# A change to a kernel

A Trainium2 kernel in raw Bass. Each change is traced through the code before it is run; then its result is given, and at the end why.

## The inputs

From the reference program:

~~~python
D_MODEL = 1024
BATCH = 1
SEQ = 2048
DEPTH = 2
DEC_BATCH = 1
DEC_SEQ = 32
PAST_LEN = 2048
CHUNK = 64
Q_BLOCK = 128
HEAD_DIM = 64
D_MIX = D_MODEL
A_WIDTH = D_MIX // 2
A_HEADS = A_WIDTH // HEAD_DIM
A_KV_HEADS = A_HEADS // 4
A_GROUP = A_HEADS // A_KV_HEADS
IDX_HEADS = A_HEADS
IDX_DIM = HEAD_DIM
IDX_W_SCALE = (IDX_HEADS * IDX_DIM) ** -0.5
TOPK_MAX = 256
B_WIDTH = D_MIX // 4
B_HEADS = B_WIDTH // HEAD_DIM
C_WIDTH = D_MIX // 4
C_HEADS = C_WIDTH // HEAD_DIM
ROPE_THETA = 10000.0
EPS = 1e-6
_SIZES = (A_WIDTH, A_KV_HEADS * HEAD_DIM, A_KV_HEADS * HEAD_DIM, A_WIDTH,
          IDX_HEADS * IDX_DIM, IDX_DIM, IDX_HEADS,
          B_WIDTH, B_WIDTH, B_WIDTH, B_WIDTH,
          C_WIDTH, C_WIDTH, C_WIDTH, C_WIDTH)
SPLIT_IDX = tuple(int(s) for s in np.cumsum(_SIZES)[:-1])
N_IN = int(sum(_SIZES))
kernel_name = 'hymba_dsa_hgrn2_retention_stream_step'
_drawn_inputs = setup_inputs
def setup_inputs(seed: int = 0) -> dict:
    key = jax.random.key(seed)
    ks = jax.random.split(key, 16)
    nrm = jax.random.normal
    f32 = jnp.float32
    return {
        'x_prompt': nrm(ks[0], (BATCH, SEQ, D_MODEL), f32),
        'x_sample': nrm(ks[1], (DEC_BATCH, DEC_SEQ, D_MODEL), f32),
        'cache_k': nrm(ks[2], (DEPTH, DEC_BATCH, PAST_LEN, A_KV_HEADS, HEAD_DIM), f32),
        'cache_v': nrm(ks[3], (DEPTH, DEC_BATCH, PAST_LEN, A_KV_HEADS, HEAD_DIM), f32),
        'cache_idx_k': nrm(ks[4], (DEPTH, DEC_BATCH, PAST_LEN, IDX_DIM), f32),
        'state_hgrn': 0.5 * nrm(ks[5], (DEPTH, DEC_BATCH, B_HEADS, HEAD_DIM, HEAD_DIM), f32),
        'state_ret': 4.0 * nrm(ks[6], (DEPTH, DEC_BATCH, C_HEADS, HEAD_DIM, HEAD_DIM), f32),
        'norm_g': 1.0 + 0.02 * nrm(ks[7], (DEPTH, D_MODEL), f32),
        'w_in': nrm(ks[8], (DEPTH, D_MODEL, N_IN), f32) * (D_MODEL ** -0.5),
        'q_norm_g': 1.0 + 0.02 * nrm(ks[9], (DEPTH, HEAD_DIM), f32),
        'k_norm_g': 1.0 + 0.02 * nrm(ks[10], (DEPTH, HEAD_DIM), f32),
        'hgrn_lb_logits': 0.5 * nrm(ks[11], (DEPTH, B_WIDTH), f32),
        'hgrn_norm_g': 1.0 + 0.02 * nrm(ks[12], (DEPTH, HEAD_DIM), f32),
        'ret_norm_g': 1.0 + 0.02 * nrm(ks[13], (DEPTH, HEAD_DIM), f32),
        'w_out': nrm(ks[14], (DEPTH, D_MIX, D_MODEL), f32) * (D_MIX ** -0.5),
    }
def setup_inputs(seed=0):
    import zlib
    import numpy as np
    out = dict(_drawn_inputs(seed))
    spreads = {}
    factors = {'q_norm_g': 27.395, 'hgrn_norm_g': 7.044, 'ret_norm_g': 6.365}
    for name, (base, spread) in spreads.items():
        noise = np.random.default_rng([zlib.crc32(name.encode()), seed]).standard_normal(out[name].shape)
        drawn = base * np.exp(spread * noise) if base else spread * noise
        out[name] = __import__('jax').numpy.asarray(drawn.astype(out[name].dtype))
    for name, factor in factors.items():
        out[name] = (out[name] * factor).astype(out[name].dtype)
    return out
~~~

## The kernel

This version passes the check below. Parts that the changes do not touch are left out, as marked.

~~~python
from contextlib import ExitStack
import numpy as np
import concourse.bass as bass
from concourse import mybir
F32 = mybir.dt.float32
BF16 = mybir.dt.bfloat16
F16 = mybir.dt.float16
I32 = mybir.dt.int32
ALU = mybir.AluOpType
ACT = mybir.ActivationFunctionType
AX_X = mybir.AxisListType.X
P = 128
HD = 64
HALF = HD // 2
CHUNK = 64
A_HEADS, KV_HEADS = 8, 2
GRP = A_HEADS // KV_HEADS
EPS = 1e-6
IDX_W_SCALE = (A_HEADS * HD) ** -0.5
WIN = 32
NIT = 24
# ... lines 22 to 24 left out
UNSCALE = 1.0 / W_SCALE
W_STAGES = 4
MASKED = 30000.0
GROUPS = [("bqf", 512), ("big", 512), ("cqk", 512), ("cvg", 512), ("iq", 512), ("kvi", 328), ("aq", 512), ("ag", 512)]
GI = {n: i for i, (n, _) in enumerate(GROUPS)}
GOFF = {n: sum(w for _, w in GROUPS[:i]) for i, (n, _) in enumerate(GROUPS)}
# ... lines 31 to 36 stand in the diff
class Steps:
    def __init__(self, eng, sem, base=0):
        self.eng, self.sem, self.base, self.n = eng, sem, base, 0
    def __call__(self, ins):
        self.n += 1
        ins.then_inc(self.sem, 1)
        self.eng.wait_ge(self.sem, self.base + self.n)
def build(nc, xin, cache_k, cache_v, cache_i, st_h, st_r, norm_g, w_in, q_g, k_g, lb_logits, h_g, r_g, w_out,
          c_rope, c_ident, c_causal, c_dmat, c_lrow, c_ksc, c_gt, c_bmask, c_pow,
          xs, k_p, v_p, ik_p, hg_p, rt_p, k_s, v_s, ik_s, hg_s, rt_s):
    DEPTH, D = w_in.shape[0], w_out.shape[3]
    DC = D // P
    SEQ = k_p.shape[1]
    TS = k_s.shape[1]
    PAST = cache_k.shape[2]
    NB = SEQ // P
    NPB = PAST // P
    K_P, K_S = min(256, SEQ // 4), min(256, (PAST + TS) // 4)
    NBLK = NB + 1
    def scratch(name, shape, dt=F32):
        return nc.dram_tensor(name, shape, dt, kind="Internal").ap()
# ... lines 58 to 60 left out
    def rows(b):
        return (b * P, P) if b < NB else (SEQ, TS)
    def recurrent_half(l, sem):
        with ExitStack() as ctx:
            def sb(name, shape, dt=F32):
                return ctx.enter_context(nc.sbuf_tensor(name, shape, dt))
# ... lines 67 to 89 left out
            k2T, k2, elast = sb("k2T", [P, 2, P]), sb("k2", [P, 2, P]), sb("elast", [P, 2])
# ... lines 91 to 111 left out
            def ps(name):
                return ctx.enter_context(nc.psum_tensor(name, [P, 512], F32))
            PJ = [ps(f"PJ{i}") for i in range(PJ_BANKS)]
            TR = [ps("TR0"), ps("TR1")]
            ATT, OU = ps("ATT"), ps("OU")
# ... lines 117 to 142 left out
            def weights(g, c, half):
                n0, wd = DC * GOFF[GROUPS[g][0]] + c * GROUPS[g][1], GROUPS[g][1]
# ... lines 145 to 154 left out
            def _(sp):
                def load_x(b):
                    r0, T = rows(b)
                    sp.dma_start(x[0:T, :], xs[l, r0:r0 + T, :]).then_inc(x_in, 16)
# ... lines 159 to 498 left out
                    def step(ins, done=None, value=None):
                        if done is not None:
                            ins.then_inc(done, 1)
                            dve.wait_ge(done, value)
                            return
                        n[0] += 1
                        ins.then_inc(dve_step, 1)
                        dve.wait_ge(dve_step, base + n[0])
# ... lines 507 to 679 left out
    def attention_half(l, sem):
        with ExitStack() as ctx:
            def sb(name, shape, dt=F32):
                return ctx.enter_context(nc.sbuf_tensor(name, shape, dt))
# ... lines 684 to 687 left out
            va = [sb("va_p", [P, NB, 2, HD + 1]), sb("va_s", [P, NPB + 1, 2, HD + 1])]
# ... lines 689 to 692 left out
            WMAX = max(SEQ, LS)
            sc = [sb("sc0", [P, WMAX]), sb("sc1", [P, WMAX])]
            rl = sb("rl", [P, 3, 512])
            mneg = [sb(f"mneg{i}", [P, WMAX], BF16) for i in range(3)]
# ... lines 697 to 702 left out
            pt = sb("pt", [P, 3, 512])
            oT = sb("oT", [P, 2, 512])
            yTh, yTl = sb("yTh", [P, DC, P], F16), sb("yTl", [P, DC, P], F16)
            on, rs = sb("on", [P, 512]), sb("rs", [P, 8])
            mxt, mx = sb("mxt", [P, 8, 5]), sb("mx", [P, 8])
            md = sb("md", [P, 2, 8, P], BF16)
# ... lines 709 to 722 stand in the diff
            def keys_of(j):
                b = seq[j]
                return (0, (b + 1) * P, K_P) if b < NB else (1, PAST + TS, K_S)
            def searched(j):
                _, W, K = keys_of(j)
                return W > K
            def tiles(W):
                return [(c, min(512, W - c)) for c in range(0, W, 512)]
            def key_blocks(W):
                return [(c, min(P, W - c)) for c in range(0, W, P)]
            def nth(j):
                return sum(searched(i) for i in range(j))
            def nth_of_parity(j):
                return sum(searched(i) for i in range(j % 2, j, 2))
            def idx_tiles(j):
                if not searched(j):
                    return []
                ts = tiles(keys_of(j)[1])
                return [(h, c0, wd, len(ts[g:g + 2])) for g in range(0, len(ts), 2) for h in range(8) for c0, wd in ts[g:g + 2]]
# ... lines 742 to 748 stand in the diff
                return len(idx_tiles(j))
            def n_qk(j):
                return len(max_tiles(j))
            def n_main(j):
                return len(steps(j))
            items = [("p", n) for n in range(3)] + [("w", n) for n in range(DC // 2)] + [("s", n) for n in range(3)]
            W_ITEM, S_ITEM = 3, 3 + DC // 2
            def pair_of(i):
                kind, n = items[i]
                if kind == "w":
                    return (stg[i % 2][:, 0:2 * D].rearrange("p (c n) -> p c n", c=2), wo[0][:, 2 * n:2 * n + 2, :],
                            wo[1][:, 2 * n:2 * n + 2, :], W_SCALE)
                c = "ps".index(kind)
                return stg[i % 2][:, 0:(SEQ, LS)[c]], keys[c][n][0][:], keys[c][n][1][:], 1.0
            N_DMA = {("p", 0): 2, ("p", 1): 2, ("p", 2): 1, ("s", 0): 4, ("s", 1): 4, ("s", 2): 3}
            def staged(i):
# ... lines 765 to 833 stand in the diff
                def go(d, src, name):
                    sp.dma_start(d, src).then_inc(s[name], 16)
# ... lines 836 to 869 stand in the diff
                        sp.wait_ge(*paired(i - 2))
                    if kind == "w":
                        go(buf[:, 0:2 * D], w_out[l, :, 2 * n:2 * n + 2, :], name)
                        return
                    dst = buf[:, 0:SEQ] if kind == "p" else buf[:, PAST:LS]
                    cols = slice(0, SEQ) if kind == "p" else slice(SEQ, SEQ + TS)
                    if n == 2:
                        go(dst, ikT_d[:, cols], name)
                    else:
# ... lines 879 to 913 stand in the diff
            def _(pe):
                mm = nc.tensor.matmul
                key_pairs_seen = []
                def key_pair(c, n):
                    if (c, n) not in key_pairs_seen:
                        key_pairs_seen.append((c, n))
# ... lines 920 to 932 stand in the diff
                    h, _, c0, wd = max_tiles(j)[k]
                    if k == 0:
                        pe.wait_ge(s[f"b_q{j % 3}"], 16 * (j // 3 + 1))
                    key_pair(c, h // GRP)
                    mm(take_bank("qk", j, k)[0:T, 0:wd], q16[:, j % 3, h * T:(h + 1) * T], keys[c][h // GRP][0][:, c0:c0 + wd],
                       start=True, stop=True).then_inc(s["qk_ok"], 1)
                def indexer(j, k):
                    c = keys_of(j)[0]
                    T = queries(j)
                    h, c0, wd, _ = idx_tiles(j)[k]
# ... lines 943 to 948 left out
                    mm(ps[0:T, 0:wd], q, keys[c][2][1][:, c0:c0 + wd], start=False, stop=True).then_inc(s["idx_ok"], 1)
                def logits_by_key(j, i):
                    c = keys_of(j)[0]
                    T = queries(j)
                    k0, kw, kv = steps(j)[i]
                    n = before(j, n_main) + i + 1
                    if i == 0:
                        pe.wait_ge(s["md_ok"], j + 1)
                        pe.wait_ge(s["mneg_ok"], j + 1)
# ... lines 958 to 966 left out
                def values(j, i):
                    c = keys_of(j)[0]
                    T = queries(j)
                    k0, kw, kv = steps(j)[i]
                    n = before(j, n_main) + i + 1
                    if j == 0 and i == 0:
# ... lines 973 to 982 stand in the diff
                    pe.wait_ge(s["oT_ok"], 2 * j + kv + 1)
                    if kv == 0:
                        if j >= 1:
                            pe.wait_ge(s["res_ok"], 2 * j)
                    else:
                        pe.wait_ge(s["on_ok"], 2 * j + 1)
                    for p in range(4):
                        last = nc.tensor.transpose(X[0:T, p * P:p * P + HD + 1],
                                                   oT[0:HD + 1, kv, p * T:(p + 1) * T], ident[0:HD + 1, 0:HD + 1])
                    last.then_inc(s["oX_ok"], 1)
                def y_turn(j, half):
                    T = queries(j)
                    if half == 0:
                        pe.wait_ge(s["on_ok"], 2 * j + 2)
                    else:
                        pe.wait_ge(s["yTl_ok"], 2 * j + 1)
                    for c in range(4):
                        last = nc.tensor.transpose(X[:, c * P:c * P + T],
                                                   yt[0:T, j % 2, (4 * half + c) * P:(4 * half + c + 1) * P], ident[0:T, 0:T])
                    last.then_inc(s["yX_ok"], 1)
                def project(j, half):
                    T = queries(j)
                    if half == 0:
                        pe.wait_ge(s["yTl_ok"], 2 * j + 2)
                    else:
                        pe.wait_ge(s["res_ok"], 2 * j + 1)
                    if j == 0 and half == 0:
                        pe.wait_ge(s["lo_ok"], S_ITEM)
                    cols = slice(half * 512, (half + 1) * 512)
                    for c in range(DC):
                        mm(X[0:T, :], yTh[:, c, 0:T], wo[0][:, c, cols], start=(c == 0), stop=False)
                        mm(X[0:T, :], yTh[:, c, 0:T], wo[1][:, c, cols], start=False, stop=False)
                        last = mm(X[0:T, :], yTl[:, c, 0:T], wo[0][:, c, cols], start=False, stop=(c == DC - 1))
                    last.then_inc(s["op_ok"], 1)
# ... lines 1017 to 1029 stand in the diff
                def relu(j, k):
                    T = queries(j)
                    wd = idx_tiles(j)[k][2]
                    n = before(j, n_idx) + k + 1
                    act.wait_ge(s["idx_ok"], n)
                    if n > 3:
                        act.wait_ge(s["acc_ok"], n - 3)
                    A(rl[0:T, (n - 1) % 3, 0:wd], ax_bank("idx", j, k)[0:T, 0:wd], ACT.Relu).then_inc(s["relu_ok"], 1)
                def exponential(j, i):
                    T = queries(j)
                    kw = steps(j)[i][1]
                    n = before(j, n_main) + i + 1
                    act.wait_ge(s["qkt_ok"], n)
                    if n > 3:
                        act.wait_ge(s["pv_ok"], n - 3)
                    A(pt[0:kw, (n - 1) % 3, 0:4 * T], LG[(n - 1) % 3][0:kw, 0:4 * T], ACT.Exp,
                      scale=HD ** -0.5).then_inc(s["exp_ok"], 1)
                def out_copy(j, kv):
# ... lines 1048 to 1055 stand in the diff
                    A(signs[0:T, 0:W], sc[j % 2][0:T, 0:W], ACT.Sign, scale=-1.0, bias=small[j % 2]["mid"][0:T, :],
                      accum_out=small[j % 2]["cnta"][0:T, :]).then_inc(s["cnt_ok"], 1)
                def y_high(j, half):
                    T = queries(j)
                    act.wait_ge(s["yX_ok"], 2 * j + half + 1)
                    if j >= 1 and half == 0:
# ... lines 1062 to 1076 stand in the diff
                G.memset(va[0][:, :, :, HD:HD + 1], 2.0 * W_SCALE)
                G.memset(va[1][:, :, :, HD:HD + 1], 2.0 * W_SCALE)
                G.memset(onesb[:], 1.0)
                for i in range(4):
                    last = G.tensor_copy(identb[:, i, :], ident[:])
                last.then_inc(s["b_prep"], 1)
                def pair(n, _):
                    i = S_ITEM + n
                    pool.wait_ge(*staged(i))
                    src, hi, lo, _ = pair_of(i)
                    G.tensor_copy(hi, src).then_inc(s["pair_hi"], 1)
                    pool.wait_ge(s["pair_hi"], n + 1)
                    G.tensor_tensor(lo, src, hi, ALU.subtract).then_inc(s["pair_ok"], 1)
                def max_diagonal(j, _):
                    T = queries(j)
                    pool.wait_ge(s["mx_ok"], j + 1)
                    if j >= 2:
                        pool.wait_ge(s["qkt_ok"], before(j - 1, n_main))
                    G.tensor_tensor(md[0:T, j % 2, :, 0:T], identb[0:T, 0, 0:T].unsqueeze(1).broadcast_to([T, 8, T]),
                                    mx[0:T, :].unsqueeze(2).broadcast_to([T, 8, T]), ALU.mult).then_inc(s["md_ok"], 1)
                def bisect(j, i):
                    _, W, K = keys_of(j)
                    T = queries(j)
                    v = {n: t[0:T, :] for n, t in small[j % 2].items()}
                    n = NIT * nth(j) + i + 1
                    pool.wait_ge(s["cnt_ok"], n)
                    G.tensor_scalar(v["dlt"], v["cnta"], float(W - 2 * K), stp[0:T, j % 2, i:i + 1],
                                    ALU.is_le, ALU.mult).then_inc(s["dlt_ok"], 1)
                    pool.wait_ge(s["dlt_ok"], n)
# ... lines 1106 to 1125 stand in the diff
                    n = before(j, n_qk) + k + 1
                    if k == 0 and j >= 1:
                        dve.wait_ge(s["mx_ok"], j)
                    dve.wait_ge(s["qk_ok"], n)
                    if n > 2:
                        dve.wait_ge(s["max_ok"], n - 2)
                    V.tensor_tensor_reduce(out=junk[0:T, n % 2, 0:wd], in0=ax_bank("qk", j, k)[0:T, 0:wd],
                                           in1=mneg[j % 3][0:T, c0:c0 + wd], scale=1.0, scalar=-3e38, op0=ALU.add, op1=ALU.max,
                                           accum_out=mxt[0:T, h, i:i + 1]).then_inc(s["max_ok"], 1)
                def maxima(j, _):
                    T = queries(j)
                    nt = len(tiles(keys_of(j)[1]))
                    dve.wait_ge(s["max_ok"], before(j + 1, n_qk))
                    if j >= 1:
                        dve.wait_ge(s["md_ok"], j)
                    step(V.tensor_reduce(mx[0:T, :], mxt[0:T, :, 0:nt], AX_X, ALU.max))
                    V.tensor_scalar(mx[0:T, :], mx[0:T, :], -1.0, None, ALU.mult).then_inc(s["mx_ok"], 1)
                def normalise(j, kv):
                    T = queries(j)
                    x3 = X[0:T, :].rearrange("p (h d) -> p h d", h=4)
                    dve.wait_ge(s["oX_ok"], 2 * j + kv + 1)
# ... lines 1147 to 1156 left out
                    V.tensor_tensor(yt[0:T, j % 2, 0:512], yt[0:T, j % 2, 0:512], on[0:T, :], ALU.mult).then_inc(s["on_ok"], 1)
                def y_low(j, half):
# ... lines 1159 to 1162 left out
                def residual(j, half):
# ... lines 1164 to 1169 left out
                def accumulate(j, k):
                    T = queries(j)
                    h, c0, wd, back = idx_tiles(j)[k]
# ... lines 1173 to 1178 left out
                    if h == 0:
                        V.tensor_scalar(o, src, w1, None, ALU.mult).then_inc(s["acc_ok"], 1)
                    else:
                        dve.wait_ge(s["acc_ok"], n - back)
                        V.scalar_tensor_tensor(out=o, in0=src, scalar=w1, in1=o, op0=ALU.mult,
                                               op1=ALU.add).then_inc(s["acc_ok"], 1)
                def bracket(j, _):
                    W, T = keys_of(j)[1], queries(j)
                    v = {n: t[0:T, :] for n, t in small[j % 2].items()}
                    dve.wait_ge(s["acc_ok"], before(j + 1, n_idx))
                    if nth(j) == 0:
                        dve.wait_ge(s["b_const"], 16)
                    step(V.tensor_reduce(v["rng"], sc[j % 2][0:T, 0:W], AX_X, ALU.max, apply_absolute_value=True))
                    step(V.tensor_scalar(v["rng"], v["rng"], 1e-30, 2.0, ALU.max, ALU.mult))
                    step(V.tensor_scalar(v["rng"].bitcast(I32), v["rng"].bitcast(I32), 0x7F800000, None, ALU.bitwise_and))
                    step(V.tensor_scalar(stp[0:T, j % 2, :], pw[0:T, :], v["rng"], None, ALU.mult))
# ... lines 1195 to 1231 stand in the diff
        ident = whole.enter_context(nc.sbuf_tensor("ident", [P, P], F32))
        oml = whole.enter_context(nc.sbuf_tensor("oml", [P, DEPTH, 2], F32))
        lbt = whole.enter_context(nc.sbuf_tensor("lbt", [P, DEPTH, 2], F32))
        copied, lb_in, lb_step, lb_exp = sem("copied"), sem("lb_in"), sem("lb_step"), sem("lb_exp")
        with ExitStack() as ctx:
# ... lines 1237 to 1240 left out
            def _(sp):
# ... lines 1242 to 1247 left out
            def _(act):
# ... lines 1249 to 1251 left out
            def _(dve):
# ... lines 1253 to 1275 left out
        with nc.Fori(0, DEPTH) as l:
            recurrent_half(l, layer_sem)
            attention_half(l, layer_sem)
            with nc.Block() as block:
                @block.gpsimd
                def _(pool):
# ... lines 1282 to 1305 left out
    for v, T in enumerate((P, ts)):
# ... lines 1307 to 1312 left out
def column_order():
    sizes = [("aq", 512), ("ak", 128), ("av", 128), ("ag", 512), ("iq", 512), ("ik", 64), ("iw", 8), ("bq", 256),
             ("bf", 256), ("bi", 256), ("bg", 256), ("cq", 256), ("ck", 256), ("cv", 256), ("cg", 256)]
    at, cols = 0, {}
    for n, wd in sizes:
# ... lines 1318 to 1322 left out
    parts = {"bqf": "bq bf", "big": "bi bg", "cqk": "cq ck", "cvg": "cv cg", "iq": "iq", "kvi": "ak av ik iw",
             "aq": "aq", "ag": "ag"}
    return np.concatenate([cols[c] for n, _ in GROUPS for c in parts[n].split()])
def kernel(x_prompt, x_sample, cache_k, cache_v, cache_idx_k, state_hgrn, state_ret, norm_g, w_in, q_norm_g,
# ... lines 1327 to 1333 left out
    seq, ts, past = xp.shape[1], xsm.shape[1], ck.shape[2]
# ... lines 1335 to 1349 left out
    for i, a in enumerate(ins):
        a = np.ascontiguousarray(a)
        arrays[f"in_{i}"] = a
        args.append(nc.dram_tensor(f"in_{i}", a.shape, mybir.dt.from_np(a.dtype), kind="ExternalInput").ap())
    for i, shape in enumerate(outs):
        args.append(nc.dram_tensor(f"out_{i}", shape, F32, kind="ExternalOutput").ap())
# ... lines 1356 to 1362 left out
~~~

## The check

Each version is built for the chip and then run in the instruction-level simulator with its race detector on. The run must end, and the outputs must be finite and agree with the reference within bounds. A version can fail by a data race, a semaphore race, a deadlock, NaN or inf, wrong values, a read of memory that it has not written, or a refusal by the build. The simulator fills memory that was never written with NaN and refuses most reads of bytes that still belong to an earlier tile.

## Change 1, to the kernel above

~~~diff
--- before.py
+++ after.py
@@ -31,6 +31,7 @@
 N_IN = sum(w for _, w in GROUPS)
 NG = len(GROUPS)
 PJ_BANKS = 4
+AX_BANKS = 3
 ACT_G = {"bqf": 1, "big": 2, "cvg": 3, "aq": 4, "ag": 5}
 DVE_G = {"big": 1, "cqk": 2, "cvg": 3, "iq": 4, "kvi": 5, "aq": 6, "ag": 7}
 DVE_STEPS = 49
@@ -709,14 +710,14 @@
             small = [{n: sb(f"{n}{i}", [P, 1]) for n in "rng mid cnta dlt lo hi chi need".split()} for i in range(2)]
             stp = sb("stp", [P, 2, NIT + 1])
             LG = [ctx.enter_context(nc.psum_tensor(f"LG{i}", [P, 512], F32)) for i in range(3)]
-            AX = [ctx.enter_context(nc.psum_tensor(f"AX{i}", [P, 512], F32)) for i in range(2)]
-            PV = [ctx.enter_context(nc.psum_tensor(f"PV{i}", [P, 512], F32)) for i in range(2)]
+            AX = [ctx.enter_context(nc.psum_tensor(f"AX{i}", [P, 512], F32)) for i in range(AX_BANKS)]
+            PV = ctx.enter_context(nc.psum_tensor("PV", [P, 512], F32))
             X = ctx.enter_context(nc.psum_tensor("X", [P, 512], F32))
             names = ("stg_in0 stg_in1 hi_ok lo_ok pair_ok b_vp b_vs b_const b_prep b_iq0 b_iq1 b_iw0 b_iw1 b_q0 b_q1 b_q2 "
                      "b_y0 b_y1 b_x0 b_x1 b_st0 b_st1 idx_ok relu_ok acc_ok qk_ok max_ok qkt_ok exp_ok pv_ok oT_ok oX_ok "
                      "on_ok yX_ok yTh_ok yTl_ok op_ok res_ok md_ok mx_ok mneg_ok pair_hi mid_ok cnt_ok dlt_ok b_step")
             s = {n: sem(n) for n in names.split()}
-            SAMPLE_AT = min(8, NB)
+            SAMPLE_AT = min(12, NB)
             seq = list(range(SAMPLE_AT)) + [NB] + list(range(SAMPLE_AT, NB))
             def queries(j):
                 return rows(seq[j])[1]
@@ -742,7 +743,7 @@
             def max_tiles(j):
                 return [(h, i, c0, wd) for i, (c0, wd) in enumerate(tiles(keys_of(j)[1])) for h in range(8)]
             def steps(j):
-                return [(k0, kw, kv) for k0, kw in key_blocks(keys_of(j)[1]) for kv in range(2)]
+                return [(k0, kw, kv) for kv in range(2) for k0, kw in key_blocks(keys_of(j)[1])]
             def before(j, f):
                 return sum(f(i) for i in range(j))
             def n_idx(j):
@@ -765,69 +766,129 @@
                 return s[f"stg_in{i % 2}"], 16 * sum(N_DMA.get(items[j], 1) for j in range(i % 2, i + 1, 2))
             def paired(i):
                 return (s["lo_ok"], i + 1) if i < S_ITEM else (s["pair_ok"], i - S_ITEM + 1)
-            def slots():
-                tasks, banks = [], []
-                def at(when, kind, j, k=0):
-                    tasks.append((when, kind, j, k))
-                def spread(t0, t1, n):
-                    return [t0 + (t1 - t0) * (i + 0.5) / n for i in range(n)]
-                for t in range(-3, NBLK + 1):
-                    if 0 <= t < NBLK:
-                        n = n_main(t)
-                        back = n_main(t - 1) if t else 2
-                        for i in range(n):
-                            lead = max(t - 0.22 + 0.01 * i, t - (2 - i) / back) if i < 2 else t + (i - 1) / n - 1e-4
-                            at(lead, "logits", t, i)
-                            at(max(lead + 1e-5, t + (i - 0.5) / n), "exp", t, i)
-                            at(t + (i + 1) / n - 5e-5, "values", t, i)
-                        for kv in range(2):
-                            at(t + (n - 1 + kv) / n - 4e-5, "out_copy", t, kv)
-                    if 0 <= t - 1 < NBLK:
-                        for k, f in enumerate((0.04, 0.12)):
-                            at(t + f, "out_turn", t - 1, k)
-                            at(t + f + 0.04, "normalise", t - 1, k)
-                        for k, f in enumerate((0.24, 0.34)):
-                            at(t + f, "y_turn", t - 1, k)
-                            at(t + f + 0.03, "y_high", t - 1, k)
-                            at(t + f + 0.06, "y_low", t - 1, k)
-                        for k, f in enumerate((0.46, 0.62)):
-                            at(t + f, "project", t - 1, k)
-                            at(t + f + 0.08, "residual", t - 1, k)
-                    if 0 <= t + 1 < NBLK:
-                        for k, f in enumerate(spread(t + 0.01, t + 0.66, n_qk(t + 1))):
-                            banks.append((f, "qk", t + 1, k))
-                        at(t + 0.73, "max", t + 1)
-                        at(t + 0.74, "max_diagonal", t + 1)
-                    if 0 <= t + 2 < NBLK:
-                        if searched(t + 2):
-                            for i, f in enumerate(spread(t + 0.0, t + 0.88, NIT)):
-                                at(f, "count", t + 2, i)
-                                at(f + 1e-6, "bisect", t + 2, i)
-                        at(t + 0.93, "mask", t + 2)
-                    if 0 <= t + 3 < NBLK and searched(t + 3):
-                        for k, f in enumerate(spread(t + 0.03, t + 0.84, n_idx(t + 3))):
-                            banks.append((f, "idx", t + 3, k))
-                        at(t + 0.95, "bracket", t + 3)
-                for n in range(DC // 2):
-                    at(-0.9 + 0.2 * n, "w_high", n)
-                    at(-0.85 + 0.2 * n, "w_low", n)
-                for n in range(3):
-                    at(1.9 + n, "pair", n)
-                banks.sort()
-                for u, (f, kind, j, k) in enumerate(banks):
-                    f1 = min(f + 0.05, banks[u + 1][0] + 2e-6) if u + 1 < len(banks) else f + 0.05
-                    f2 = min(f + 0.08, banks[u + 2][0] + 4e-6) if u + 2 < len(banks) else f + 0.08
-                    at(f, kind, j, k)
-                    if kind == "qk":
-                        at(f1, "running_max", j, k)
+            def plan():
+                heads = {e: {} for e in ("SP", "PE", "ACT", "POOL", "DVE")}
+                def job(eng, kind, j, k, cost, wish, *needs):
+                    heads[eng].setdefault(kind, []).append(((kind, j, k), cost, wish, needs))
+                def spread(t0, t1, i, n):
+                    return t0 + (t1 - t0) * (i + 0.5) / n
+                for n, (kind, _) in enumerate(items):
+                    free = [] if n < 2 else [("pair", n - 2 - S_ITEM, 0) if n - 2 >= S_ITEM else ("low_half", n - 2, 0)]
+                    job("SP", "load_item", n, 0, 200, -3 + n / 100 if n < S_ITEM else 1.2 + n, *free)
+                    if n < S_ITEM:
+                        job("ACT", "high_half", n, 0, 1900, -3 + n if n < W_ITEM else 0.2 + 0.1 * n, ("load_item", n, 0))
+                        job("DVE", "low_half", n, 0, 2400, -3 + n if n < W_ITEM else 0.2 + 0.1 * n, ("high_half", n, 0))
                     else:
-                        at(f1, "relu", j, k)
-                        at(f2, "accumulate", j, k)
-                return sorted(tasks), [b[1:] for b in banks]
-            timetable, ax_uses = slots()
+                        job("POOL", "pair", n - S_ITEM, 0, 8000, 2.0 + n, ("load_item", n, 0))
+                job("SP", "load_v", 0, 0, 200, -1.5)
+                job("SP", "load_v", 1, 0, 200, 0.5)
+                uses_bank = {}
+                main, relus = [], []
+                for j in range(NBLK):
+                    T, W = queries(j), keys_of(j)[1]
+                    c = keys_of(j)[0]
+                    key2 = [("low_half", 2, 0)] if c == 0 else [("pair", 2, 0)]
+                    def key(kv):
+                        return ("low_half", kv, 0) if c == 0 else ("pair", kv, 0)
+                    old = [i for i in range(j) if searched(i)]
+                    job("SP", "load_q", j, 0, 100, j - 2, *([("logits", j - 3, n_main(j - 3) - 1)] if j >= 3 else []))
+                    job("SP", "load_y", j, 0, 100, j - 0.6, *([("y_turn", j - 2, 1)] if j >= 2 else []))
+                    job("SP", "load_x", j, 0, 100, j - 0.5, *([("store", j - 2, 0)] if j >= 2 else []))
+                    job("SP", "store", j, 0, 100, j + 1.8, ("residual", j, 1))
+                    if searched(j):
+                        n = n_idx(j)
+                        two = [("accumulate", j - 2, n_idx(j - 2) - 1)] if j >= 2 and searched(j - 2) else []
+                        job("SP", "load_idx", j, 0, 200, j - 4, *two)
+                        first = [("mask", old[-2], 3)] if len(old) >= 2 and old[-2] == j - 2 else []
+                        for k, (h, c0, wd, _) in enumerate(idx_tiles(j)):
+                            wish = spread(j - 2.97, j - 2.17, k, n)
+                            job("PE", "idx", j, k, 0.88 * wd + 8, wish, ("load_idx", j, 0), *key2)
+                            uses_bank["idx", j, k] = ("relu", j, k)
+                            job("ACT", "relu", j, k, 0.833 * wd + 60, wish + 0.02, ("idx", j, k),
+                                *([("accumulate",) + relus[-3]] if len(relus) >= 3 else []))
+                            relus.append((j, k))
+                            job("DVE", "accumulate", j, k, 1.04 * wd + (240 if h else 70), wish + 0.03, ("relu", j, k), *first)
+                        job("DVE", "bracket", j, 0, 1.04 * W + 1100, j - 2.05, ("accumulate", j, n - 1))
+                        for i in range(NIT):
+                            wish = spread(j - 2.0, j - 1.12, i, NIT)
+                            job("ACT", "count", j, i, 0.833 * W + 300, wish, ("bisect", j, i - 1) if i else ("bracket", j, 0))
+                            job("POOL", "bisect", j, i, 750, wish + 1e-6, ("count", j, i))
+                        done = [("bisect", j, NIT - 1)]
+                        parts = (0.55 * W + 650, 1.04 * W + 400, 2.15 * W + 100, 2.15 * W + 180)
+                    else:
+                        done, parts = [], (60, 60, 60, 300)
+                    for i, cost in enumerate(parts):
+                        job("DVE", "mask", j, i, cost, j - 1.07 + 0.001 * i, *done,
+                            *([("logits", j - 3, n_main(j - 3) - 1)] if j >= 3 else []))
+                    n = n_qk(j)
+                    for k, (h, i, c0, wd) in enumerate(max_tiles(j)):
+                        wish = spread(j - 0.99, j - 0.34, k, n)
+                        job("PE", "qk", j, k, 0.44 * wd + 4, wish, ("load_q", j, 0), ("mask", j, 2), key(h // GRP))
+                        uses_bank["qk", j, k] = ("running_max", j, k)
+                        job("DVE", "running_max", j, k, 1.04 * wd + 100, wish + 0.02, ("qk", j, k), ("mask", j, 3),
+                            *([("max", j - 1, 0)] if j else []))
+                    job("DVE", "max", j, 0, 500, j - 0.27, ("running_max", j, n - 1), *([("max_diagonal", j - 1, 0)] if j else []))
+                    job("POOL", "max_diagonal", j, 0, 2000, j - 0.26, ("max", j, 0),
+                        *([("logits", j - 2, n_main(j - 2) - 1)] if j >= 2 else []))
+                    n = n_main(j)
+                    for i, (k0, kw, kv) in enumerate(steps(j)):
+                        wish = j + (i - 1) / n if i > 1 else j - 0.02 + 0.01 * i
+                        job("PE", "logits", j, i, 7.0 * T + 20, wish, ("max_diagonal", j, 0), key(kv),
+                            *([("exp",) + main[-3]] if len(main) >= 3 else []))
+                        job("ACT", "exp", j, i, 3.33 * T + 60, wish + 1e-5, ("logits", j, i),
+                            *([("values",) + main[-3]] if len(main) >= 3 else []))
+                        before_first = [("out_copy", j - (kv == 0), 1 - kv)] if k0 == 0 and (j or kv) else []
+                        job("PE", "values", j, i, 7.0 * T + 60, j + (i + 1) / n, ("exp", j, i), ("load_v", c, 0), *before_first)
+                        main.append((j, i))
+                    for kv in range(2):
+                        job("ACT", "out_copy", j, kv, 3.33 * T + 60, j + 0.5 * (kv + 1), ("values", j, (kv + 1) * n // 2 - 1),
+                            *([("out_turn", j - 1, kv)] if j else []))
+                        job("PE", "out_turn", j, kv, 450, j + 1.04 + 0.08 * kv, ("out_copy", j, kv),
+                            *([("normalise", j, 0)] if kv else [("residual", j - 1, 1)] if j else []))
+                        job("DVE", "normalise", j, kv, 620 + 560 * kv, j + 1.08 + 0.08 * kv, ("out_turn", j, kv), ("load_y", j, 0))
+                    for h in range(2):
+                        job("PE", "y_turn", j, h, 8.0 * T + 100, j + 1.24 + 0.1 * h, ("y_low", j, 0) if h else ("normalise", j, 1))
+                        job("ACT", "y_high", j, h, 3.33 * T + 60, j + 1.27 + 0.1 * h, ("y_turn", j, h),
+                            *([("project", j - 1, 1)] if j else []))
+                        job("DVE", "y_low", j, h, 4.16 * T + 160, j + 1.3 + 0.1 * h, ("y_high", j, h))
+                    for h in range(2):
+                        job("PE", "project", j, h, 5300, j + 1.46 + 0.16 * h, ("residual", j, 0) if h else ("y_low", j, 1),
+                            ("low_half", S_ITEM - 1, 0))
+                        job("DVE", "residual", j, h, 720, j + 1.54 + 0.16 * h, ("project", j, h), ("load_x", j, 0))
+                lag = {"SP": 5000, "PE": 250, "ACT": 180, "POOL": 200, "DVE": 120}
+                seen, clock, order, banks = {}, dict.fromkeys(heads, 0.0), {e: [] for e in heads}, []
+                at = {(e, kind): 0 for e in heads for kind in heads[e]}
+                while True:
+                    best = None
+                    for e in heads:
+                        pick = None
+                        for kind, jobs in heads[e].items():
+                            if at[e, kind] == len(jobs):
+                                continue
+                            name, cost, wish, needs = jobs[at[e, kind]]
+                            if name in uses_bank and len(banks) >= AX_BANKS:
+                                needs = needs + (uses_bank[banks[-AX_BANKS]],)
+                            if all(x in seen for x in needs):
+                                start = max([clock[e]] + [seen[x] for x in needs])
+                                if pick is None or (start, wish) < pick[:2]:
+                                    pick = (start, wish, kind, name, cost)
+                        if pick and (best is None or pick[0] < best[1][0]):
+                            best = (e, pick)
+                    if best is None:
+                        break
+                    e, (start, _, kind, name, cost) = best
+                    at[e, kind] += 1
+                    clock[e] = start + cost
+                    seen[name] = clock[e] + lag[e]
+                    order[e].append(name)
+                    if name in uses_bank:
+                        banks.append(name)
+                assert all(at[e, kind] == len(heads[e][kind]) for e, kind in at), [heads[e][kind][at[e, kind]] for e, kind in at if at[e, kind] < len(heads[e][kind])]
+                return order, banks
+            order, ax_uses = plan()
             ax_of = {use: u for u, use in enumerate(ax_uses)}
             def ax_bank(kind, j, k):
-                return AX[ax_of[kind, j, k] % 2]
+                return AX[ax_of[kind, j, k] % AX_BANKS]
             block = ctx.enter_context(nc.Block())
             @block.sync
             def _(sp):
@@ -836,34 +897,40 @@
                 def twice(dst, src, name):
                     go(dst[0:HD], src, name)
                     go(dst[HD:P], src, name)
-                def load_idx(j):
-                    if not searched(j):
-                        return
+                def load_idx(j, _):
                     T = queries(j)
                     if j >= 2 and searched(j - 2):
                         sp.wait_ge(s["idx_ok"], before(j - 1, n_idx))
+                        sp.wait_ge(s["acc_ok"], before(j - 1, n_idx))
                     go(iq16[:, j % 2, 0:8 * T], iq16_d[seq[j], :, 0:8 * T], f"b_iq{j % 2}")
-                    if j >= 2 and searched(j - 2):
-                        sp.wait_ge(s["acc_ok"], before(j - 1, n_idx))
                     go(iw[0:T, j % 2, :], iw_d[seq[j], 0:T, :], f"b_iw{j % 2}")
-                def load_q(j):
+                def load_q(j, _):
                     T = queries(j)
                     if j >= 3:
                         sp.wait_ge(s["qkt_ok"], before(j - 2, n_main))
                     go(q16[:, j % 3, 0:8 * T], q16_d[seq[j], :, 0:8 * T], f"b_q{j % 3}")
-                def load_yx(j):
-                    r0, T = rows(seq[j])
+                def load_y(j, _):
+                    T = queries(j)
                     if j >= 2:
                         sp.wait_ge(s["yX_ok"], 2 * (j - 1))
                     go(yt[0:T, j % 2, :], y_d[seq[j], 0:T, :], f"b_y{j % 2}")
+                def load_x(j, _):
+                    r0, T = rows(seq[j])
                     if j >= 2:
                         sp.wait_ge(s[f"b_st{j % 2}"], 16 * (j // 2))
                     go(xr[0:T, j % 2, :], xs[l, r0:r0 + T, :], f"b_x{j % 2}")
-                def store(j):
+                def store(j, _):
                     r0, T = rows(seq[j])
                     sp.wait_ge(s["res_ok"], 2 * j + 2)
                     go(xs[l + 1, r0:r0 + T, :], xr[0:T, j % 2, :], f"b_st{j % 2}")
-                def load_item(i):
+                def load_v(c, _):
+                    for h in range(2):
+                        if c == 0:
+                            go(va[0][:, :, h, 0:HD], v_p[l, :, h * HD:(h + 1) * HD].rearrange("(b p) d -> p b d", p=P), "b_vp")
+                        else:
+                            go(va[1][:, 0:NPB, h, 0:HD], cache_v[l, :, :, h * HD:(h + 1) * HD], "b_vs")
+                            go(va[1][0:TS, NPB, h, 0:HD], v_s[l, :, h * HD:(h + 1) * HD], "b_vs")
+                def load_item(i, _):
                     kind, n = items[i]
                     name, buf = f"stg_in{i % 2}", stg[i % 2]
                     if i >= 2:
@@ -879,35 +946,11 @@
                         twice(dst, kT_d[n * HD:(n + 1) * HD, cols], name)
                     if kind == "s":
                         twice(buf[:, 0:PAST], cache_i[l, :, :] if n == 2 else cache_k[l, n * HD:(n + 1) * HD, :], name)
-                load_item(0)
-                load_item(1)
-                load_q(0)
-                for j in range(4):
-                    load_idx(j)
-                load_item(2)
+                does = {"load_idx": load_idx, "load_q": load_q, "load_y": load_y, "load_x": load_x, "store": store,
+                        "load_v": load_v, "load_item": load_item}
                 go(pw[:], c_pow[:, :], "b_const")
-                load_q(1)
-                for i in range(3, 6):
-                    load_item(i)
-                for h in range(2):
-                    go(va[0][:, :, h, 0:HD], v_p[l, :, h * HD:(h + 1) * HD].rearrange("(b p) d -> p b d", p=P), "b_vp")
-                load_yx(0)
-                load_item(6)
-                load_yx(1)
-                load_q(2)
-                for h in range(2):
-                    go(va[1][:, 0:NPB, h, 0:HD], cache_v[l, :, :, h * HD:(h + 1) * HD], "b_vs")
-                    go(va[1][0:TS, NPB, h, 0:HD], v_s[l, :, h * HD:(h + 1) * HD], "b_vs")
-                for j in range(1, NBLK + 1):
-                    if j + 3 < NBLK:
-                        load_idx(j + 3)
-                    if j <= 3:
-                        load_item(S_ITEM + j - 1)
-                    if 3 <= j + 2 < NBLK:
-                        load_q(j + 2)
-                    store(j - 1)
-                    if j + 1 < NBLK:
-                        load_yx(j + 1)
+                for kind, j, k in order["SP"]:
+                    does[kind](j, k)
                 sp.wait_ge(s["b_st0"], 16 * ((NBLK + 1) // 2))
                 sp.wait_ge(s["b_st1"], 16 * (NBLK // 2))
             @block.tensor
@@ -920,13 +963,13 @@
                         pe.wait_ge(*paired(items.index(("ps"[c], n))))
                 def take_bank(kind, j, k):
                     u = ax_of[kind, j, k]
-                    if u >= 2:
-                        kind2, j2, k2 = ax_uses[u - 2]
+                    if u >= AX_BANKS:
+                        kind2, j2, k2 = ax_uses[u - AX_BANKS]
                         if kind2 == "qk":
                             pe.wait_ge(s["max_ok"], before(j2, n_qk) + k2 + 1)
                         else:
                             pe.wait_ge(s["relu_ok"], before(j2, n_idx) + k2 + 1)
-                    return AX[u % 2]
+                    return AX[u % AX_BANKS]
                 def logits_by_query(j, k):
                     c = keys_of(j)[0]
                     T = queries(j)
@@ -973,10 +1016,10 @@
                         pe.wait_ge(s["b_vp"], 32)
                     if seq[j] == NB and i == 0:
                         pe.wait_ge(s["b_vs"], 64)
-                    if j >= 1 and k0 == 0:
-                        pe.wait_ge(s["oT_ok"], 2 * (j - 1) + kv + 1)
+                    if k0 == 0 and (j or kv):
+                        pe.wait_ge(s["oT_ok"], 2 * j + kv)
                     pe.wait_ge(s["exp_ok"], n)
-                    mm(PV[kv][0:HD + 1, 0:4 * T], va[c][0:kw, k0 // P, kv, :], pt[0:kw, (n - 1) % 3, 0:4 * T],
+                    mm(PV[0:HD + 1, 0:4 * T], va[c][0:kw, k0 // P, kv, :], pt[0:kw, (n - 1) % 3, 0:4 * T],
                        start=(k0 == 0), stop=(k0 + kw == keys_of(j)[1])).then_inc(s["pv_ok"], 1)
                 def out_turn(j, kv):
                     T = queries(j)
@@ -1017,13 +1060,12 @@
                 does = {"qk": logits_by_query, "idx": indexer, "logits": logits_by_key, "values": values,
                         "out_turn": out_turn, "y_turn": y_turn, "project": project}
                 pe.wait_ge(s["b_prep"], 1)
-                for _, kind, j, k in timetable:
-                    if kind in does:
-                        does[kind](j, k)
+                for kind, j, k in order["PE"]:
+                    does[kind](j, k)
             @block.scalar
             def _(act):
                 A = nc.scalar.activation
-                def high_half(i):
+                def high_half(i, _):
                     act.wait_ge(*staged(i))
                     src, hi, _, scale = pair_of(i)
                     A(hi, src, ACT.Copy, scale=scale).then_inc(s["hi_ok"], 1)
@@ -1048,8 +1090,8 @@
                     T = queries(j)
                     if j >= 1:
                         act.wait_ge(s["oX_ok"], 2 * (j - 1) + kv + 1)
-                    act.wait_ge(s["pv_ok"], before(j + 1, n_main) - 1 + kv)
-                    A(oT[0:HD + 1, kv, 0:4 * T], PV[kv][0:HD + 1, 0:4 * T], ACT.Copy).then_inc(s["oT_ok"], 1)
+                    act.wait_ge(s["pv_ok"], before(j, n_main) + (kv + 1) * n_main(j) // 2)
+                    A(oT[0:HD + 1, kv, 0:4 * T], PV[0:HD + 1, 0:4 * T], ACT.Copy).then_inc(s["oT_ok"], 1)
                 def count(j, i):
                     W, T = keys_of(j)[1], queries(j)
                     act.wait_ge(s["mid_ok"], (NIT + 1) * nth(j) + i + 1)
@@ -1062,15 +1104,10 @@
                         act.wait_ge(s["op_ok"], 2 * j)
                     A(yTh[:, 4 * half:4 * half + 4, 0:T], X[:].rearrange("p (c t) -> p c t", c=4)[:, :, 0:T],
                       ACT.Copy).then_inc(s["yTh_ok"], 1)
-                def w_high(n, _):
-                    high_half(W_ITEM + n)
                 does = {"relu": relu, "exp": exponential, "out_copy": out_copy, "count": count, "y_high": y_high,
-                        "w_high": w_high}
-                for i in range(W_ITEM):
-                    high_half(i)
-                for _, kind, j, k in timetable:
-                    if kind in does:
-                        does[kind](j, k)
+                        "high_half": high_half}
+                for kind, j, k in order["ACT"]:
+                    does[kind](j, k)
             @block.gpsimd
             def _(pool):
                 G = nc.gpsimd
@@ -1106,20 +1143,17 @@
                     G.tensor_scalar(v["mid"], v["mid"], v["dlt"], stp[0:T, j % 2, i + 1:i + 2],
                                     ALU.add, ALU.subtract).then_inc(s["mid_ok"], 1)
                 does = {"pair": pair, "max_diagonal": max_diagonal, "bisect": bisect}
-                for _, kind, j, k in timetable:
-                    if kind in does:
-                        does[kind](j, k)
+                for kind, j, k in order["POOL"]:
+                    does[kind](j, k)
             @block.vector
             def _(dve):
                 V = nc.vector
                 step = Steps(dve, s["b_step"])
-                def low_half(i):
+                def low_half(i, _):
                     dve.wait_ge(s["hi_ok"], i + 1)
                     src, hi, lo, scale = pair_of(i)
                     V.scalar_tensor_tensor(out=lo, in0=src, scalar=scale, in1=hi, op0=ALU.mult,
                                            op1=ALU.subtract).then_inc(s["lo_ok"], 1)
-                def w_low(n, _):
-                    low_half(W_ITEM + n)
                 def running_max(j, k):
                     T = queries(j)
                     h, i, c0, wd = max_tiles(j)[k]
@@ -1195,37 +1229,39 @@
                     if seq[j] < NB:
                         step(V.memset(sc[j % 2][0:CHUNK, W - CHUNK:W], -BIG))
                     V.memset(v["mid"], 0.0).then_inc(s["mid_ok"], 1)
-                def mask(j, _):
+                def mask(j, part):
                     _, W, K = keys_of(j)
                     T = queries(j)
                     out = mneg[j % 3][0:T, 0:W]
-                    if j >= 3:
+                    if part == 0 and j >= 3:
                         dve.wait_ge(s["qkt_ok"], before(j - 2, n_main))
                     if not searched(j):
-                        step(V.memset(out, 0.0))
-                        V.memset(mneg[j % 3][0:CHUNK, W - CHUNK:W], -MASKED).then_inc(s["mneg_ok"], 1)
-                        dve.wait_ge(s["mneg_ok"], j + 1)
+                        if part == 3:
+                            step(V.memset(out, 0.0))
+                            V.memset(mneg[j % 3][0:CHUNK, W - CHUNK:W], -MASKED).then_inc(s["mneg_ok"], 1)
+                            dve.wait_ge(s["mneg_ok"], j + 1)
                         return
                     v = {n: t[0:T, :] for n, t in small[j % 2].items()}
                     x, gt_hi, last = sc[j % 2][0:T, 0:W], ghi[0:T, 0:W], stp[0:T, j % 2, NIT:NIT + 1]
-                    dve.wait_ge(s["mid_ok"], (NIT + 1) * (nth(j) + 1))
-                    step(V.tensor_tensor(v["lo"], v["mid"], last, ALU.subtract))
-                    step(V.tensor_tensor(v["hi"], v["mid"], last, ALU.add))
-                    step(V.tensor_scalar(out, x, v["lo"], None, ALU.is_ge))
-                    step(V.tensor_scalar(gt_hi, x, v["hi"], None, ALU.is_gt, ALU.add, accum_out=v["chi"]))
-                    step(V.tensor_scalar(v["need"], v["chi"], -1.0, float(K), ALU.mult, ALU.add))
-                    step(V.tensor_tensor_scan(x, out, gt_hi, 0.0, ALU.add, ALU.subtract))
-                    step(V.scalar_tensor_tensor(out=out, in0=x, scalar=v["need"], in1=out, op0=ALU.is_le, op1=ALU.mult))
-                    step(V.tensor_tensor(out, out, gt_hi, ALU.max))
-                    V.tensor_scalar(out, out, -1.0, MASKED, ALU.add, ALU.mult).then_inc(s["mneg_ok"], 1)
-                    dve.wait_ge(s["mneg_ok"], j + 1)
+                    if part == 0:
+                        dve.wait_ge(s["mid_ok"], (NIT + 1) * (nth(j) + 1))
+                        step(V.tensor_tensor(v["lo"], v["mid"], last, ALU.subtract))
+                        step(V.tensor_tensor(v["hi"], v["mid"], last, ALU.add))
+                        step(V.tensor_scalar(out, x, v["lo"], None, ALU.is_ge))
+                    elif part == 1:
+                        step(V.tensor_scalar(gt_hi, x, v["hi"], None, ALU.is_gt, ALU.add, accum_out=v["chi"]))
+                        step(V.tensor_scalar(v["need"], v["chi"], -1.0, float(K), ALU.mult, ALU.add))
+                    elif part == 2:
+                        step(V.tensor_tensor_scan(x, out, gt_hi, 0.0, ALU.add, ALU.subtract))
+                    else:
+                        step(V.scalar_tensor_tensor(out=out, in0=x, scalar=v["need"], in1=out, op0=ALU.is_le, op1=ALU.mult))
+                        step(V.tensor_tensor(out, out, gt_hi, ALU.max))
+                        V.tensor_scalar(out, out, -1.0, MASKED, ALU.add, ALU.mult).then_inc(s["mneg_ok"], 1)
+                        dve.wait_ge(s["mneg_ok"], j + 1)
                 does = {"running_max": running_max, "max": maxima, "normalise": normalise, "y_low": y_low, "residual": residual,
-                        "accumulate": accumulate, "bracket": bracket, "mask": mask, "w_low": w_low}
-                for i in range(W_ITEM):
-                    low_half(i)
-                for _, kind, j, k in timetable:
-                    if kind in does:
-                        does[kind](j, k)
+                        "accumulate": accumulate, "bracket": bracket, "mask": mask, "low_half": low_half}
+                for kind, j, k in order["DVE"]:
+                    does[kind](j, k)
     with ExitStack() as whole:
         def sem(name):
             return whole.enter_context(nc.semaphore(name))
~~~

### Trace

1. The diff, hunk by hunk.
 - `AX_BANKS = 3` is added.
 - `AX` goes from 2 to 3 PSUM banks and `PV` from 2 to 1. `SAMPLE_AT` becomes 12.
 - `steps(j)` now runs all key blocks of kv 0, then all of kv 1.
 - `slots()` is replaced by `plan()`, a greedy list scheduler giving a per-engine `order` and `ax_uses`.
 - SP: `load_yx` is split into `load_y` and `load_x`, `load_v` is new, and the `acc_ok` wait moves ahead of the iq16 load. The hand-written issue list is replaced by `order["SP"]`.
 - PE: `take_bank` uses modulus 3; `values` waits on `oT_ok` at `2 * j + kv` and writes the single `PV`.
 - ACT: `out_copy` waits on a new `pv_ok` count; `high_half` is scheduled.
 - POOL: walks `order["POOL"]`.
 - DVE: `mask` is split into four parts; `low_half` is scheduled; the order comes from `order["DVE"]`.

2. PSUM space. LG 3 + AX 3 + PV 1 + X 1 = 8 banks of 2 KiB, exactly the eight banks per partition. It fits.

3. Single PV bank: can kv 1 overwrite kv 0 before it is copied? With n steps for a block, kv 0 covers 0..n/2-1. `out_copy(j,0)` waits on `pv_ok` at before + n/2, and kv 1 at before + n. For j=0, W=128, n=2: counts 1 and 2. The first `values` of kv 1 waits on `oT_ok` at 1, which is out_copy(0,0). For j=1, kv 0 waits on 2, which is out_copy(0,1). For j=12 (sample), W=2080 gives 17 blocks, n=34, with copies at +17 and +34. `start=(k0 == 0)` opens each group only after the earlier one is copied. This closes.

4. AX rotation. Use u waits for use u-3's reader through `max_ok` or `relu_ok`, and `ax_bank` has the same modulus. PE appends to `banks` in the same order as it issues. Within each kind the jobs are FIFO, so the counts `before(...) + k + 1` stay valid. This closes.

5. SP. `load_q(j)` waits for the logits of j-3; `load_y(j)` waits on `yX_ok` at 2(j-1). `load_x(2)` waits on `b_st0` at 16, which is store 0. `load_v` gives `b_vp` 2 x 16 = 32 and `b_vs` 4 x 16 = 64, matching the PE waits. The final waits total 9 and 8 stores at NBLK=17, which is right. `load_idx` is issued only for searched blocks, as the early return did before. These close.

6. Split mask. Parts 0 to 3 are FIFO within their kind on DVE. `ghi`, `chi` and `need` are used only inside them in the printed lines. Each dependent instruction follows a `step`, which waits on completion. `running_max(j)` is planned after ("mask", j, 3). `accumulate(j+2)` on the same `sc` parity is planned after mask(j,3) by `first`. This closes.

7. Bisection semaphores. `mid_ok` has two incrementers: bracket on DVE, `V.memset(v["mid"], 0.0).then_inc(s["mid_ok"], 1)`, and bisect on POOL, `...ALU.subtract).then_inc(s["mid_ok"], 1)`. `count(j,i)` waits on `(NIT + 1) * nth(j) + i + 1`. That numbering assumes block j's 25 increments are complete before block j+1's bracket adds one. What keeps that order?
 In the removed timetable, `mask` of block t+2 stood at t+0.93 and `bracket` of block t+3 at t+0.95. Both were on DVE, and mask waits on `mid_ok` at `(NIT + 1) * (nth(j) + 1)`. So DVE could not reach the next bracket until all 25 increments were in.

8. What orders them in `plan()`? The job is `job("DVE", "bracket", j, 0, 1.04 * W + 1100, j - 2.05, ("accumulate", j, n - 1))`. Its only need is its own last accumulate. The kinds are separate queues, so bracket(j+1) may precede mask(j,0). `bracket` itself waits only on `acc_ok`, on `b_const` when nth is 0, and on its own steps.

9. Does the plan really place them that way? K_P=256, so j=0 (W=128) and j=1 (W=256) are not searched; j=2 (W=384) and j=3 (W=512) are.
 - For both j=2 and j=3 `first` is empty, because `old` has fewer than two entries. Both sets of accumulates therefore become ready soon after low_half 2.
 - j=3 has 8 accumulates of about 0.77 us, roughly 6 us.
 - Bisection of j=2 is a serial chain. Count costs 0.833*384+300 = 620, lag 180, bisect 750, lag 200: about 1750 ns per trip, and 24 trips make about 42 us.
 - mask(2,0) needs bisect(2,23), so DVE cannot start it until that chain ends. bracket(3) costs 1632 ns and is ready many trips earlier. The selector takes the smallest `start`, with `wish` only breaking ties. The early DVE competitors (low halves, small maxima for blocks 0 and 1, and others) do not fill the chain, and running_max(2) itself needs mask(2,3).
 So bracket(3) is placed in the middle of block 2's bisection.

10. The machine's values. bracket(2) sets `mid_ok` to 1. count(2,0) waits 1, and bisect(2,0) makes it 2. Suppose bisect(2,m-1) has left m+1 and count(2,m) is running. bracket(3) on DVE adds one, giving m+2. That is exactly the threshold of count(2,m+1), which should mean bisect(2,m) has written `mid`. The wait can now be met by DVE's increment instead of POOL's. ACT may then read `small[0]["mid"]` and rewrite `cnta` while POOL is still using them. Could another wait save it? `count` has no wait but `mid_ok`, and bracket(3) has none on POOL's progress. The engines run independently and synchronise only through semaphores, as the Trainium skill's architecture page says, so nothing else orders the two.

11. Could `cnt_ok` or `dlt_ok` suffer likewise? Each has one incrementing engine, and count and bisect jobs are FIFO, so their numbering holds. Only `mid_ok` mixes engines. The last trip is hit too: mask(2,0) waits on 25, which bracket(3)'s increment lets through after bisect(2,22), one bisection early.

12. Deadlock? The early increment only loosens waits. The plan assigns every job under an assert, and its needs mirror most of the runtime waits. Lines 958-966 of `logits_by_key` are left out, so their waits cannot be checked. No cycle shows in the printed lines.

13. Weighing. The PV, AX, SP and mask changes hold. The fault is `mid_ok`: increments from DVE's bracket(j+1) and POOL's bisect(j) are unordered, and either can meet the wait of count(j,i) on ACT. It arises at the first pair of searched blocks in layer 0. The data race on `mid` and `cnta` is a consequence of that ambiguous wait, and wrong thresholds would follow later. The forecast is a semaphore race, with a data race the nearest alternative.

Verdict before the run: it fails with a semaphore race (chance of passing: 5 in 100).

### Result

The version failed with a semaphore race.

~~~text
SemaphoreRace: DVE (I-13641) increments semaphore 220:mid_ok from 6 to 7 and is not ordered after Activation (I-9198)'s wait for it >= 5, which can be met by Pool (I-11993) (incremented it to 5) and also by this update: on hardware the wait may pass after either.
~~~

## Trying a fix

Steps 7 to 10 found it: `count(2,4)` on ACT waits for `mid_ok` >= 5, POOL's `bisect(2,3)` gives that 5, and DVE's 6 to 7 is bracket(3). The repair can put bracket behind the previous block's `mask` part 0, whose existing wait covers all 25 increments.

~~~diff
--- before.py
+++ after.py
@@ -809,5 +809,6 @@
                             relus.append((j, k))
                             job("DVE", "accumulate", j, k, 1.04 * wd + (240 if h else 70), wish + 0.03, ("relu", j, k), *first)
-                        job("DVE", "bracket", j, 0, 1.04 * W + 1100, j - 2.05, ("accumulate", j, n - 1))
+                        job("DVE", "bracket", j, 0, 1.04 * W + 1100, j - 2.05, ("accumulate", j, n - 1),
+                            *([("mask", old[-1], 0)] if old else []))
                         for i in range(NIT):
                             wish = spread(j - 2.0, j - 1.12, i, NIT)
~~~

DVE now passes `mask(old[-1], 0)`, with its wait for every earlier `mid_ok` increment, before the next bracket adds one. That also orders `count(3,0)` behind `count(2,23)`. Only `mask` consumes the bisection, and its parts were already FIFO behind the earlier mask, so no dependency cycle is added. The greedy placement shifts, however, so AX banks could still strand the plan, and waits in left-out lines could hide a second fault. Passing is likelier than not. Chance of passing: 75 in 100.

The patched version passed the check.

The run confirms that DVE's increment is now ordered by `mask` part 0; the patched version was not run on a chip. This is a cure. It gives up the overlap of a bracket's reduction with the previous bisection, although only the final `memset` had to wait. A `mid_ok` wait before that `memset`, with the last `bisect` as a planned need, could also serve, so the repair need not go through `mask`; no run tested that.

## Why change 1 failed

An increment of a counted semaphore is safe when it is ordered after the wait that does not count it, or after the increments which that wait counted. The next `bracket` had neither order. The old timetable supplied the second by placing DVE's `mask` before it.

A chip could be harmed too (not run): after the extra increment each later wait of that block can pass one bisection early. The Trainium skill's architecture page says that engines synchronise only through semaphores.

The trace in hindsight. The forecast was right. Steps 7 and 8 decided it. Step 9's costs recount correctly (620, 1750, 1632 ns), but its placement rested on an estimate of DVE's other work; the message settles that the bracket came mid-bisection. Step 12 touched left-out lines of `logits_by_key`. The patched version ends, which does not settle that doubt for the failing version. The data race on `mid` and `cnta` was named as a consequence, and the patched version removes its cause.

To carry over. When a fixed issue order is replaced by a scheduler, list each semaphore that two engines increment and check that issue order on one engine or a wait still puts each increment after the waits that do not count it, or after the increments which those waits count.
